# A change to a kernel

A Trainium2 kernel in Tile for eight cores. Each change is traced through the code before it is run; then its result is given, and at the end why.

## The inputs

From the reference program:

~~~python
D_MODEL = 2048
BATCH = 1
SEQ = 512
DEPTH = 1
N_META = 16
D_MIX = D_MODEL
ATTN_WIDTH = D_MIX // 2
MLSTM_WIDTH = D_MIX - ATTN_WIDTH
ATTN_HEAD_DIM = 64
ATTN_HEADS = ATTN_WIDTH // (2 * ATTN_HEAD_DIM)
ATTN_V_DIM = 2 * ATTN_HEAD_DIM
ROPE_THETA = 10000.0
Q_BLOCK = 128
PAD_LEN = Q_BLOCK - N_META
MLSTM_HEADS = 4
MLSTM_V_DIM = MLSTM_WIDTH // MLSTM_HEADS
MLSTM_QK_DIM = MLSTM_V_DIM // 2
MLSTM_CHUNK = 64
CONV_WIDTH = 4
FORGET_BIAS_INIT = 3.0
PEER_HEADS = 8
PEER_N_KEYS = 128
PEER_N_EXPERTS = PEER_N_KEYS * PEER_N_KEYS
PEER_SUB_DIM = 128
PEER_KEY_DIM = 2 * PEER_SUB_DIM
PEER_TOPK = 16
PEER_TOK_BLOCK = 128
EPS = 1e-6
NEG = -1e30
IN_SIZES = (
    ATTN_HEADS * 2 * ATTN_HEAD_DIM,
    ATTN_HEADS * 2 * ATTN_HEAD_DIM,
    ATTN_HEADS * ATTN_V_DIM,
    MLSTM_HEADS * MLSTM_QK_DIM,
    MLSTM_HEADS * MLSTM_QK_DIM,
    MLSTM_HEADS * MLSTM_V_DIM,
    MLSTM_HEADS * MLSTM_V_DIM,
    MLSTM_HEADS,
    MLSTM_HEADS,
)
IN_COLS = sum(IN_SIZES)
def setup_float32(seed: int = 0) -> dict:
    key = jax.random.key(0)
    ks = jax.random.split(key, 18)
    f32 = jnp.float32
    nrm = lambda k, shape, scale: scale * jax.random.normal(k, shape, f32)
    return {
        'x': nrm(ks[0], (BATCH, SEQ, D_MODEL), 1.0),
        'meta_tokens': nrm(ks[1], (N_META, D_MODEL), 1.0),
        'norm_mix_w': 1.0 + nrm(ks[2], (DEPTH, D_MODEL), 0.02),
        'w_in': nrm(ks[3], (DEPTH, D_MODEL, IN_COLS), D_MODEL ** -0.5),
        'attn_lambda_qk': nrm(ks[4], (DEPTH, 4, ATTN_HEAD_DIM), 0.1),
        'attn_subln_w': 1.0 + nrm(ks[5], (DEPTH, ATTN_V_DIM), 0.02),
        'mlstm_conv_w': nrm(ks[6], (DEPTH, CONV_WIDTH, 2 * MLSTM_HEADS * MLSTM_QK_DIM), CONV_WIDTH ** -0.5),
        'mlstm_conv_b': nrm(ks[7], (DEPTH, 2 * MLSTM_HEADS * MLSTM_QK_DIM), 0.02),
        'mlstm_i_b': nrm(ks[8], (DEPTH, MLSTM_HEADS), 0.1),
        'mlstm_f_b': FORGET_BIAS_INIT + nrm(ks[9], (DEPTH, MLSTM_HEADS), 0.5),
        'mlstm_norm_w': 1.0 + nrm(ks[10], (DEPTH, MLSTM_WIDTH), 0.02),
        'w_out': nrm(ks[11], (DEPTH, D_MIX, D_MODEL), D_MIX ** -0.5),
        'norm_ffn_w': 1.0 + nrm(ks[12], (DEPTH, D_MODEL), 0.02),
        'peer_w_q': nrm(ks[13], (DEPTH, D_MODEL, PEER_HEADS * PEER_KEY_DIM), D_MODEL ** -0.5),
        'peer_sub_keys': nrm(ks[14], (DEPTH, PEER_HEADS, 2, PEER_N_KEYS, PEER_SUB_DIM), PEER_SUB_DIM ** -0.5),
        'peer_u': nrm(ks[15], (DEPTH, PEER_N_EXPERTS, D_MODEL), D_MODEL ** -0.5),
        'peer_v': nrm(ks[16], (DEPTH, PEER_N_EXPERTS, D_MODEL), D_MODEL ** -0.5),
        'norm_final_w': 1.0 + nrm(ks[17], (D_MODEL,), 0.02),
    }
def setup_float32(seed=0):
    import zlib
    import numpy as np
    out = dict(_drawn_inputs(seed))
    spreads = {}
    factors = {'norm_mix_w': 2.743,
     'attn_lambda_qk': 8.0,
     'attn_subln_w': 5.126,
     'mlstm_conv_b': 8.0,
     'mlstm_i_b': 64.0,
     'mlstm_norm_w': 8.0,
     'norm_ffn_w': 8.0,
     'peer_w_q': 6.42,
     'peer_sub_keys': 6.43,
     'peer_u': 7.066,
     'peer_v': 6.408,
     'norm_final_w': 8.004}
    for name, (base, spread) in spreads.items():
        noise = np.random.default_rng([zlib.crc32(name.encode()), seed]).standard_normal(out[name].shape)
        drawn = base * np.exp(spread * noise) if base else spread * noise
        out[name] = __import__('jax').numpy.asarray(drawn.astype(out[name].dtype))
    for name, factor in factors.items():
        out[name] = (out[name] * factor).astype(out[name].dtype)
    return out
def setup_inputs():
    return {k: jnp.asarray(v).astype(jnp.bfloat16) for k, v in setup_float32(0).items()}
~~~

## The kernel

This version passes the check below. Parts that the changes do not touch are left out, as marked.

~~~python
from contextlib import ExitStack
import numpy as np
import concourse.bass as bass
import concourse.tile as tile
from concourse import mybir
from concourse.kernels.custom_comms.mesh import (
    tile_mesh_allgather_device,
    tile_mesh_alltoall_device,
    tile_mesh_reducescatter_device,
)
F = mybir.dt.float32
B = mybir.dt.bfloat16
H = mybir.dt.float16
U32 = mybir.dt.uint32
AF = mybir.ActivationFunctionType
ALU = mybir.AluOpType
AX = mybir.AxisListType
RG = [list(range(8))]
EPS = 1e-6
ALL = ("core_a", "core_b", "hbm")
def input_shard_spec():
    return {
        "peer_w_q": (None, None, ALL),
        "peer_sub_keys": (None, ALL, None, None, None),
        "peer_u": (None, ALL, None),
        "peer_v": (None, ALL, None),
        "mlstm_norm_w": (None, ALL),
        "mlstm_i_b": (None, ("core_a", "core_b")),
        "mlstm_f_b": (None, ("core_a", "core_b")),
    }
def _tables():
# ... lines 32 to 45 left out
    lut = np.tile(np.arange(16, dtype=np.float32)[None, :], (16, 1)).reshape(1, 256).repeat(128, 0)
# ... lines 47 to 52 left out
def kernel(tc, ins, outs, dbg=None):
    nc = tc.nc
    te, ve, se, ge, sy = nc.tensor, nc.vector, nc.scalar, nc.gpsimd, nc.sync
# ... lines 56 to 58 left out
    x1d = nc.dram_tensor("x1d", [64, 2048], H)
    z1d = nc.dram_tensor("z1d", [8, 528], F)
    pid = nc.partition_id()
    hd = pid // 2
    AO, BO, CO = 0, 65536, 131072
    NB = {"z": 3, "tp": 2, "at": 3}
    with (
        tc.tile_pool(name="big", bufs=1) as big,
        tc.tile_pool(name="ps", bufs=1, space=bass.MemoryType.PSUM) as psp,
    ):
        cnt = [0]
        def sb(name, shape, dt, off):
            cnt[0] += 1
            return big.tile(list(shape), dt, name=name, offset=off, tag=f"{name}_{cnt[0]}")
        def ps(kind, dt=F):
            n = 512 if dt == F else 1024
            cnt[0] += 1
            return psp.tile([128, n], dt, name=f"ps{cnt[0]}", tag=kind, bufs=NB[kind])
        alt = [0]
        def acc():
            alt[0] += 1
            return ps("z" if alt[0] % 2 else "at")
        cur = [0]
        def bump(name, shape, dt):
            n = int(np.prod(shape[1:])) * mybir.dt.size(dt)
            n = (n + 31) // 32 * 32
            t = sb(name, shape, dt, cur[0])
            cur[0] += n
            return t
        def rsqrt(dst, src, scale):
            se.activation(dst, src, AF.Sqrt, bias=epsT[0:dst.shape[0]], scale=scale)
            ve.reciprocal(dst, dst)
        C2 = CO + 12288
        TOP = 212800
        PERS = TOP - 4608
        cur[0] = PERS
        identF = bump("identF", [128, 128], F)
        identB = bump("identB", [128, 128], B)
# ... lines 97 to 100 left out
        vT = bump("vT", [128, 48], F)
        cmB = bump("cmB", [128, 128], B)
        lut = bump("lut", [128, 256], F)
        epsT = bump("epsT", [128, 1], F)
# ... lines 105 to 107 left out
        def tiny(name, n, dt=F):
            return bump(name, [128, n], dt)
        winQ = sb("winQ", [128, 16, 256], B, AO)
        X = sb("X", [128, 2, 16, 528], H, AO + 8448)
# ... lines 112 to 114 left out
        ZA = sb("ZA", [8, 528], F, AO + 46592)
# ... lines 116 to 122 left out
        vecA = sb("vecA", [16, 128], B, BO + 20480)
        vec = sb("vec", [48, 128], B, BO + 20736)
        ftmp = sb("ftmp", [128, 128], F, BO + 21248)
        xmt = sb("xmt", [128, 16, 16], F, BO + 21760)
        cur[0] = C2
        rsbc = bump("rsbc", [128, 528], F)
        rcos = bump("rcos", [128, 528], F)
# ... lines 130 to 138 left out
        rowS = bump("rowS", [1, 528], F)
        rowM = sb("rowM", [1, 528], F, C2 + 4224)
        rowI = bump("rowI", [1, 528], F)
        R = sb("R", [33, 528], F, C2 + 2112)
        onesN = bump("onesN", [1, 128], F)
        dg = [sb(f"dg{i}", [128, 5, 128], B, BO + 22784 + 1280 * i) for i in range(2)]
        rsl = bump("rsl", [128, 2, 8], F)
        rsh = bump("rsh", [128, 8], B)
        prq = bump("prq", [128, 2, 4], F)
        vmhi = bump("vmhi", [128, 5, 258], H)
        vmlo = bump("vmlo", [128, 5, 256], H)
        osig = bump("osig", [128, 4, 128], F)
        subw = bump("subw", [128, 128], F)
        subB = bump("subB", [128, 128], B)
        mnw = bump("mnw", [128, 128], B)
        m16 = mpre[:, 0:528]
        Pt = [bump(f"P{i}", [128, 2, 528], H) for i in range(2)]
        At = [bump(f"A{i}", [128, 528], H) for i in range(4)]
        ATt = [bump(f"AT{i}", [128, 5, 128], H) for i in range(4)]
        Wt = [bump(f"W{i}", [128, 512], F) for i in range(2)]
        dgm = bump("dgm", [128, 4, 128], F)
        SW = bump("SW", [128, 5, 512], H)
        mix = bump("mix", [128, 4, 260], F)
        junk = bump("junk", [128, 512], B)
        gb = bump("gb", [1, 4], F)
        gbB = bump("gbB", [1, 4], B)
        ssqp = bump("ssqp", [128, 5, 4], F)
        rs5 = tiny("rs5", 8)
        nrs = tiny("nrs", 8)
        ccol = tiny("ccol", 8)
        emt = tiny("emt", 4)
        lam = tiny("lam", 4)
        ssa = tiny("ssa", 4)
        mxs = [[tiny(f"mx{t}{c}", 4) for c in range(2)] for t in range(4)]
        Zs = [tiny(f"Z{t}", 8) for t in range(4)]
        rzs = [tiny(f"rz{t}", 2) for t in range(4)]
        dens = [tiny(f"den{t}", 1) for t in range(4)]
        assert cur[0] <= PERS, (cur[0] - PERS)
        x2 = ins["x"][0]
        x3 = x2.rearrange("(t p) d -> p t d", p=128)
        w2 = ins["w_in"][0].rearrange("(k p) c -> p k c", p=128)
        cw = ins["mlstm_conv_w"][0]
        se.dma_start(identF[:], d_f[:, 1184:1312])
        se.dma_start(vecA[:], ins["norm_mix_w"][0].rearrange("(k p) -> k p", p=128))
        for p in range(4):
            sy.dma_start(xnp[p][:], x3[:, :, p * 512:(p + 1) * 512])
            kk = slice(p * 4, p * 4 + 4)
            sy.dma_start(winQ[:, kk, 0:128], w2[:, kk, bass.ds(pid * 128, 128)])
            sy.dma_start(winQ[:, kk, 128:256], w2[:, kk, bass.ds(1024 + pid * 128, 128)])
        sy.dma_start(xm[:], ins["meta_tokens"][:, :])
        sy.dma_start(winG[:], w2[:, :, 6144:6152])
        sy.dma_start(rcos[:], d_f[:, 0:528])
        sy.dma_start(rsin[:], d_f[:, 528:1056])
        sy.dma_start(rotF[:], d_f[:, 1056:1184])
        sy.dma_start(gbB[:, 0:1], ins["mlstm_i_b"][:, :])
        sy.dma_start(gbB[:, 1:2], ins["mlstm_f_b"][:, :])
        sy.dma_start(vec[0:16], ins["norm_ffn_w"][0].rearrange("(k p) -> k p", p=128))
        mcol = (pid % 2) * 512 + hd * 128
        sy.dma_start(vec[16:20], cw[:, bass.ds(mcol, 128)])
        sy.dma_start(vec[20:21], ins["mlstm_conv_b"][:, bass.ds(mcol, 128)])
        sy.dma_start(ftmp[:], d_f[:, 1504:1632])
        sy.dma_start(cmT[:], d_f[:, 1888:2016])
        sy.dma_start(lamt[:], ins["attn_lambda_qk"][:, :, :].flatten().partition_broadcast(128))
        sy.dma_start(subB[:], ins["attn_subln_w"][0].partition_broadcast(128))
        sy.dma_start(mnw[:], ins["mlstm_norm_w"][0].partition_broadcast(128))
        sy.dma_start(blk[:], d_f[:, 1376:1504])
        sy.dma_start(lut[:], d_f[:, 1632:1888])
        for tile_, lst in ((winM, ((3072 + mcol, 0),)),
                           (winN, ((2048 + pid * 128, 0), (4096 + pid * 128, 128), (5120 + pid * 128, 256)))):
            for src, dst in lst:
                for hf in range(2):
                    kk = slice(hf * 8, hf * 8 + 8)
                    sy.dma_start(tile_[:, kk, dst:dst + 128], w2[:, kk, bass.ds(src, 128)])
        ve.tensor_copy(identB[:], identF[:])
        pv = ps("tp", B)
        te.transpose(pv[:, 0:16], vecA[:], identB[0:16, 0:16])
        ve.tensor_copy(vT[:, 0:16], pv[:, 0:16])
        ve.tensor_copy(identH[:], identF[:])
        ve.memset(onesF[:], 1.0)
        ve.memset(onesB[:], 1.0)
        ve.memset(epsT[:], EPS)
        ve.memset(ssqp[:], 0.0)
        se.activation(rsl[:, 0, 0:1], epsT[:], AF.Sqrt)
        ve.memset(onesN[:], -1.0)
        ge.memset(vmhi[:, 4], 0.0)
        ge.memset(vmlo[:, 4], 0.0)
        ge.memset(vmhi[:, :, 256:258], 1.0)
        ge.memset(SW[:, 4], 0.0)
        for i in range(4):
            ge.memset(ATt[i][:, 4], 0.0)
        ge.memset(mpre[:, 0:3], 0.0)
        ge.memset(mix[:, :, 257:260], 0.0)
        def xtrans(k):
            p, kk = divmod(k, 4)
            px = ps("tp", B)
            for t in range(4):
                te.transpose(px[:, t * 128:t * 128 + 128], xnp[p][:, t, kk * 128:(kk + 1) * 128], identB[:])
            se.activation(xhi[:, k, 16:528], px[:, 0:512], AF.Copy, scale=vT[:, k:k + 1])
            ve.scalar_tensor_tensor(xlo[:, k, 16:528], px[:, 0:512], vT[:, k:k + 1], xhi[:, k, 16:528], ALU.mult, ALU.subtract)
            t = kk
            se.activation(junk[:], xnp[p][:, t], AF.Square, accum_out=ssqp[:, t, p:p + 1])
        def metatrans():
            pxm = ps("at", B)
            for k in range(16):
                te.transpose(pxm[:, k * 16:k * 16 + 16], xm[:, k * 128:(k + 1) * 128], identB[0:16, 0:16])
            ve.tensor_tensor(xmt[:], pxm[:, 0:256].rearrange("p (k t) -> p k t", k=16), vT[:, 0:16, None].to_broadcast([128, 16, 16]), ALU.mult)
            ve.tensor_copy(xhi[:, :, 0:16], xmt[:])
            ve.tensor_tensor(xlo[:, :, 0:16], xmt[:], xhi[:, :, 0:16], ALU.subtract)
        def vectrans():
            pv = ps("at", B)
            te.transpose(pv[:, 0:21], vec[0:21, :], identB[0:21, 0:21])
            ve.tensor_copy(vT[:, 16:37], pv[:, 0:21])
            for j in range(4):
                ge.tensor_scalar(diag[:, j], identF[:], vT[:, 32 + j:33 + j], None, ALU.mult)
            ge.tensor_copy(gb[:, 0:1], gbB[:, 0:1])
            ge.tensor_scalar(gb[:, 1:2], gbB[:, 1:2], -1.0, None, ALU.mult)
            ge.tensor_scalar(nrs[:, 5:6], vT[:, 36:37], 0.5, None, ALU.mult)
            ge.tensor_copy(cmB[:], ftmp[:])
            ge.tensor_copy(rotH[:], rotF[:])
        order = ExitStack()
        order.enter_context(tc.manual_schedule(engines={mybir.EngineType.PE, mybir.EngineType.Activation, mybir.EngineType.DVE}))
        zq, zk = ps("z"), ps("z")
        xtrans(0)
        for k in range(17):
# ... lines 263 to 268 left out
            if 9 <= k < 13:
                xp = xm[:, (k - 9) * 512:(k - 8) * 512]
                ve.scalar_tensor_tensor(Wt[0][0:16], xp, 1.0, xp, ALU.mult, ALU.mult, accum_out=ssqp[0:16, 4, k - 9:k - 8])
            for off, z in ((0, zq), (128, zk)):
                if k < 16:
                    te.matmul(z[:], winQ[:, k, off:off + 128], xhi[:, k, 16:528], start=k == 0, stop=False)
                if k > 0:
                    te.matmul(z[:], winQ[:, k - 1, off:off + 128], xlo[:, k - 1, 16:528], start=False, stop=k == 16)
        wout = [sb(f"wout{k}", [128, 2048], B, BO + 4096 * k) for k in range(16)]
        wo = ins["w_out"][0].rearrange("(k p) c -> k p c", p=128)
        scrB = tiny("scrB", 16, H)
        uslot = [4, 5, 6, 7, 8, 9, 12, 13, 10, 11, 14, 15, 0, 1, 2, 3]
# ... lines 281 to 285 left out
        def uload(e):
            us = sb(f"us{e}", [128, 2048], B, stage[e])
            sy.dma_start(us[:], u3[e])
            uss[e] = us
        def wload(ks):
            for k in ks:
                sy.dma_start(wout[k][:], wo[k])
        rot = [0]
        def utrans(e, engs, out=True):
            us, pus = uss.pop(e), []
            for hf in range(2):
                rot[0] += 1
                pu = ps(("z", "at")[rot[0] % 2], B)
                for k in range(8):
                    kk = hf * 8 + k
                    te.transpose(pu[:, k * 128:(k + 1) * 128], us[:, kk * 128:(kk + 1) * 128], identB[:])
                pus.append(pu)
            def evac():
                for hf in range(2):
                    dst = uT[e][:, hf * 8:hf * 8 + 8]
                    src = pus[hf][:].rearrange("p (k e) -> p k e", k=8)
                    if engs[hf] == "a":
                        se.copy(dst, src)
                    else:
                        ve.tensor_copy(dst, src)
            if out:
                evac()
            return evac
# ... lines 314 to 316 left out
        banks, po, pns, nvs = {}, [], {}, {}
        def raw(t):
            q = lambda c: qr[c * 64:c * 64 + 64, 16 + t * 128:144 + t * 128]
            k = lambda c, lo, hi: kr[c * 64:c * 64 + 64, lo:hi]
            n = 144 + t * 128
            for c in range(2):
                banks[t, c] = ps("at")
                if t == 3:
                    banks[3, 2 + c] = ps("tp" if c else "at")
            for c in range(2):
                b, o = (banks[3, 2 + c], 128) if t == 3 else (banks[t, c], n)
                te.matmul(b[:, o - 128:o], identB[:], cmB[:], start=True, stop=False)
            for c in range(2):
                if t == 3:
                    te.matmul(banks[3, 2 + c][:, 0:128], q(c), k(c, 400, 528), start=False, stop=True)
                else:
                    te.matmul(banks[t, c][:, n - 128:n], q(c), k(c, n - 128, n), start=False, stop=False)
                    te.matmul(banks[t, c][:, 0:n - 128], q(c), k(c, 0, n - 128), start=False, stop=True)
            if t == 3:
                for c in range(2):
                    te.matmul(banks[3, c][:, 0:400], q(c), k(c, 0, 400), start=True, stop=True)
                    nv(0, 8 * c, 8 * c + 8)
        def pieces(t, c):
            if t < 3:
                return [(0, 144 + t * 128, banks[t, c][:, 0:144 + t * 128])]
            return [(0, 400, banks[3, c][:, 0:400]), (400, 528, banks[3, 2 + c][:, 0:128])]
        def soft(t):
            for c in range(2):
                mx = mxs[t][c]
                for si, (lo, hi, src) in enumerate(pieces(t, c)):
                    ve.tensor_reduce(mx[:, si:si + 1], src, AX.X, ALU.max)
                if t == 3:
                    ve.tensor_tensor(mx[:, 0:1], mx[:, 0:1], mx[:, 1:2], ALU.max)
                ve.tensor_tensor(mx[:, 2:3], mx[:, 0:1], prq[:, 1, t:t + 1], ALU.mult)
                for si, (lo, hi, src) in enumerate(pieces(t, c)):
                    se.activation(Pt[t % 2][:, c, lo:hi], src, AF.Exp, bias=mx[:, 2:3], scale=prq[:, 0, t:t + 1],
                                  accum_out=Zs[t][:, 2 * c + si:2 * c + si + 1])
        def attn(t):
            P, Z, rz = Pt[t % 2], Zs[t], rzs[t]
            if t == 3:
                ve.tensor_tensor(Z[:, 0:4:2], Z[:, 0:4:2], Z[:, 1:4:2], ALU.add)
            ve.reciprocal(rz[:], Z[:, 0:4:2])
            ve.tensor_tensor(rz[:, 1:2], rz[:, 1:2], neglam, ALU.mult)
            n = 144 + t * 128
            ve.tensor_scalar(P[:, 1, 0:n], P[:, 1, 0:n], rz[:, 1:2], None, ALU.mult)
            ve.scalar_tensor_tensor(At[t][:, 0:n], P[:, 0, 0:n], rz[:, 0:1], P[:, 1, 0:n], ALU.mult, ALU.add)
        def atrans(t):
            A_, AT = At[t], ATt[t]
            pt = ps("tp", H)
            te.transpose(pt[:, 512:640], A_[:, 0:128], identH[:])
            for j in range(t + 1):
                te.transpose(pt[:, j * 128:(j + 1) * 128], A_[:, 16 + j * 128:144 + j * 128], identH[:])
            se.copy(AT[0:16, 4], pt[0:16, 512:640])
            se.copy(AT[:, 0:t + 1], pt[:, 0:t * 128 + 128].rearrange("p (j q) -> p j q", q=128))
        def pvmm(t):
            if not po:
                po.append(ps("z"))
            ts_ = slice(t * 128, (t + 1) * 128)
            AT = ATt[t]
            for n_, j in enumerate([4] + list(range(t + 1))):
                te.matmul(po[0][:, ts_], AT[:, j], vmhi[:, j, 0:128], start=n_ == 0, stop=False)
                te.matmul(po[0][:, ts_], AT[:, j], vmlo[:, j, 0:128], start=False, stop=n_ == t + 1)
            se.activation(junk[:, 0:128], po[0][:, ts_], AF.Square, accum_out=ssa[:, t:t + 1])
        def nv(t, k0=0, k1=16):
            if not k0:
                nvs[t] = ps("z")
            a = nvs[t]
            w = slice(0, 128) if t == 4 else slice(16 + t * 128, 144 + t * 128)
            n = 256 if t == 4 else 384
            for k in range(k0, k1):
                te.matmul(a[:, 0:n], xhi[:, k, w], winN[:, k, 0:n], start=k == 0, stop=k == 15)
        def nvout(t):
            n, a = 16 if t == 4 else 128, nvs[t]
            rr = rs5[0:n, t:t + 1]
            se.activation(vmhi[0:n, t, 0:256], a[0:n, 0:256], AF.Copy, scale=rr)
            if t < 4:
                se.activation(osig[:, t], a[:, 256:384], AF.Tanh, scale=nrs[:, t:t + 1])
            ve.scalar_tensor_tensor(vmlo[0:n, t], a[0:n, 0:256], rr, vmhi[0:n, t, 0:256], ALU.mult, ALU.subtract)
            if t < 4:
                ve.scalar_tensor_tensor(osig[:, t], osig[:, t], 1.0, mnw[:], ALU.add, ALU.mult)
        def swdims(st):
            return (16, 0) if st == 4 else (128, st * 128)
        def wexp(st):
            ns, c0 = swdims(st)
            N, W, bias = 512 - c0, (Wt[0], Wt[1], zr[1], zr[0], zt[1])[st], ccol[0:ns, st:st + 1]
            if st == 4:
                se.activation(W[0:16, 0:512], rsbc[0:16, 16:528], AF.Exp, bias=bias)
            else:
                se.activation(W[:, 0:128], dgm[:, st], AF.Exp, bias=bias)
                if N > 128:
                    se.activation(W[:, 128:N], rsbc[:, c0 + 144:528], AF.Exp, bias=bias)
        def swtile(st):
            ns, c0 = swdims(st)
            N, W = 512 - c0, (Wt[0], Wt[1], zr[1], zr[0], zt[1])[st]
            pq = ps("tp")
            kcol = slice(0, 128) if st == 4 else slice(16 + c0, 144 + c0)
            te.matmul(pq[:, 0:N], mAll[:, bass.ds(2 * hd + 1, 1), kcol].rearrange("p o n -> p (o n)"),
                      mAll[:, bass.ds(2 * hd, 1), 16 + c0:528].rearrange("p o n -> p (o n)"), start=True, stop=True)
            ve.scalar_tensor_tensor(SW[0:ns, st, c0:512], pq[0:ns, 0:N], 0.25 * 128.0 ** -0.5, W[0:ns, 0:N], ALU.mult, ALU.mult)
        def numer(t):
            pns[t] = pn = ps("at")
            ts_ = slice(t * 128, (t + 1) * 128)
            for n_, s in enumerate([4] + list(range(t + 1))):
                te.matmul(pn[:, 0:129], SW[:, s, ts_], vmhi[:, s, 128:257], start=n_ == 0, stop=False)
                te.matmul(pn[:, 0:128], SW[:, s, ts_], vmlo[:, s, 128:256], start=False, stop=n_ == t + 1)
        def mixout(t):
            pn, den = pns[t], dens[t]
            ve.tensor_scalar(den[:], pn[:, 128:129], -1.0, emt[:, t:t + 1], ALU.mult, ALU.max)
            ve.tensor_tensor(den[:], den[:], pn[:, 128:129], ALU.max)
            ve.reciprocal(den[:], den[:])
            se.activation(junk[:, 128:256], pn[:, 0:128], AF.Square, scale=den[:], accum_out=mix[:, t, 256:257])
            ve.scalar_tensor_tensor(mix[:, t, 128:256], pn[:, 0:128], den[:], osig[:, t], ALU.mult, ALU.mult)
        ve.tensor_reduce(rs5[:, 0:5], ssqp[:], AX.X, ALU.add)
        rsqrt(rs5[:, 0:5], rs5[:, 0:5], 1.0 / 2048)
        pgx, km, pb = ps("tp"), ps("at"), ps("tp")
        mpa, prot = ps("z"), [ps("at"), ps("at")]
        mpb = ps("at")
        mine = bass.ds(pid * 64 + 16, 64)
        def mproj(lo, hi):
            for k in range(lo, hi):
                te.matmul(mpa[:], winM[:, k], xhi[:, k, 16:528], start=k == 0, stop=k == 15)
        for k in range(16):
            te.matmul(pgx[0:8, 0:128], winG[:, k], X[:, :, k, mine], start=k == 0, stop=False)
        for k in range(16):
            te.matmul(pgx[0:8, 128:160], winG[:, k], X[:, :, k, 0:16], start=False, stop=k == 15)
        for k in range(16):
            te.matmul(km[:, 0:32], winQ[:, k, 128:256], X[:, :, k, 0:16], start=k == 0, stop=k == 15)
        for i, z in ((0, zq), (1, zk)):
            se.copy(Pt[i][:, 0, 16:528], z[:])
        ve.tensor_copy(rsh[:, 0:5], rs5[:, 0:5])
        for i, sc in enumerate((0.125, -0.125)):
            ve.tensor_scalar(prq[:, i], rs5[:, 0:4], sc, None, ALU.mult)
        ve.tensor_copy(rsl[:, 0, 0:5], rsh[:, 0:5])
        ve.tensor_scalar(nrs[:, 0:4], rs5[:, 0:4], 0.5, None, ALU.mult)
        ve.scalar_tensor_tensor(Pt[0][:, 1, 16:528], zq[:], 1.0, Pt[0][:, 0, 16:528], ALU.mult, ALU.subtract)
        ve.tensor_tensor(rsl[:, 1, 0:5], rs5[:, 0:5], rsl[:, 0, 0:5], ALU.subtract)
        ge.tensor_tensor(dg[1][:], identB[:, None, :].to_broadcast([128, 5, 128]), rsl[:, 1, 0:5, None].to_broadcast([128, 5, 128]), ALU.mult)
        ve.tensor_reduce(Zg[:], pgx[0:8, 0:128].rearrange("p (i t) -> p t i", i=2), AX.X, ALU.add)
        tile_mesh_allgather_device(tc, ZA[:, 16:528].rearrange("p (r t) -> p r t", r=8), Zg[:], "R p t -> S p R t", replica_groups=RG)
        ve.scalar_tensor_tensor(Pt[1][:, 1, 16:528], zk[:], 1.0, Pt[1][:, 0, 16:528], ALU.mult, ALU.subtract)
        ve.tensor_reduce(ZA[:, 0:16], pgx[0:8, 128:160].rearrange("p (i t) -> p t i", i=2), AX.X, ALU.add)
        sy.dma_start(z1d[:], ZA[:])
        hold = sy.dma_start(rowS[:], z1d[bass.ds(4 + hd, 1), :])
# ... lines 460 to 480 left out
        for i, n0 in ((0, 16), (1, 0)):
# ... lines 482 to 516 left out
        for o, src in ((slice(16, 528), ca[:]), (slice(0, 16), cb[:, 0:16])):
# ... lines 518 to 521 left out
        hold = sy.dma_start(scrB[0:1, :], mAll[0:1, 7, 512:528])
        with tc.issue_after(hold.ins):
            uload(3)
            wload(range(3, 11))
            for e in range(4, 7):
                uload(e)
        raw(2)
        nv(1)
        ve.tensor_tensor_scan(rowI[:], rowC, rowC, -3.0e38, ALU.max, ALU.max)
        ve.tensor_tensor(R[32:33, :], rowM[:], rowI[:], ALU.subtract)
        nvout(0)
        soft(2)
        Mb = ps("z")
        te.matmul(Mb[:], onesN[0:1, :], rowI[:, 16:528], start=True, stop=True)
        atrans(3)
        nv(2)
        ve.tensor_tensor(dgm[:], Mb[:].rearrange("p (j t) -> p j t", j=4), cmT[:, None, :].to_broadcast([128, 4, 128]), ALU.add)
        se.copy(rsbc[:, 16:528], Mb[:])
        pc = ps("tp")
        p3 = pc[:, 0:165].rearrange("p (t c) -> p t c", t=5)
        for t in range(5):
            sl = slice(0, 128) if t == 4 else slice(16 + t * 128, 144 + t * 128)
            te.matmul(p3[:, t], R[:, sl], identF[0:33, 0:33], start=t == 0, stop=t == 4)
        raw(1)
        attn(2)
        atrans(2)
        nvout(1)
        ve.tensor_copy(ccol[:, 0:4], p3[:, 0:4, 0])
        ve.tensor_copy(ccol[0:16, 4:5], p3[0:16, 4, 0:1])
        ve.tensor_scalar(emt[:], p3[:, 0:4, 32], 85.0, None, ALU.min)
        wexp(4)
        wexp(0)
        nv(4)
        soft(1)
        nvout(2)
        nvout(4)
        swtile(4)
        swtile(0)
        raw(0)
        wexp(1)
        wexp(2)
        wexp(3)
        nv(3)
        attn(1)
        soft(0)
        atrans(1)
        swtile(1)
        attn(0)
        nvout(3)
        se.activation(emt[:], emt[:], AF.Exp)
        se.activation(lam[:, 0:1], Zs[3][:, 0:1], AF.Sqrt)
        numer(0)
        pvmm(2)
        swtile(2)
        mixout(0)
        atrans(0)
        swtile(3)
        numer(1)
        pvmm(1)
        mixout(1)
        numer(2)
        pvmm(3)
        ve.tensor_scalar(subw[:], subB[:], 0.8, None, ALU.mult)
        def attout(a, b):
            se.activation(ssa[:, a:b], ssa[:, a:b], AF.Sqrt, bias=epsT[:], scale=1.0 / 128)
            ve.reciprocal(ssa[:, a:b], ssa[:, a:b])
            for t in range(a, b):
                ve.scalar_tensor_tensor(mix[:, t, 0:128], po[0][:, t * 128:(t + 1) * 128], ssa[:, t:t + 1], subw[:], ALU.mult, ALU.mult)
        mixout(2)
        pvmm(0)
        attout(1, 4)
        numer(3)
        attout(0, 1)
        mixout(3)
        mixr = sb("mixr", [64, 8, 260], F, C2 + 4096)
        mixT = sb("mixT", [128, 16, 128], H, C2 + 12416)
        xpad = sb("xpad", [128, 2048], B, C2)
        x1T = sb("x1T", [128, 16, 64], F, C2 + 16512)
        t1 = sb("t1", [128, 16, 64], F, C2 + 20608)
        lob = [sb(f"lob{i}", [128, 4, 64], F, C2 + 24704 + 1024 * i) for i in range(2)]
        sq = sb("sq", [128, 16, 64], B, C2 + 26752)
        own = sb("own", [128, 16, 64], H, C2 + 28800)
        x1h = sb("x1h", [128, 16, 64], H, C2 + 30848)
        wq = sb("wq", [128, 16, 256], B, C2 + 32896)
        h2 = [sb(f"h2{i}", [128, 8, 8, 64], H, C2 + 41088 + 8192 * i) for i in range(2)]
        x1n = sb("x1n", [64, 2048], H, C2 + 57472)
        keyT = sb("keyT", [128, 2, 128], F, C2 + 61568)
        keyN = sb("keyN", [128, 2, 128], B, C2 + 62592)
        rsm = sb("rsm", [64, 4], F, C2 + 64128)
        scr = sb("scr", [1, 16], F, C2 + 64416)
        scr2 = sb("scr2", [1, 16], H, C2 + 64480)
        rsv = sb("rsv", [128, 64], F, C2 + 64160)
        ge.memset(xpad[64:128], 0.0)
        xr = x2.rearrange("(a r j) d -> r a j d", r=8, j=16)
        for aa in range(4):
            sy.dma_start(xpad[aa * 16:(aa + 1) * 16], xr[bass.ds(pid, 1), aa].rearrange("r j d -> (r j) d"))
        tile_mesh_alltoall_device(tc, mixr[:], mix[:], "R (S j) a f -> S (a j) R f", replica_groups=RG)
        hold = sy.dma_start(scr[:], mixr[0:1, 7, 0:16])
        with tc.issue_after(hold.ins):
            wload(range(11, 12))
        for e in range(6):
            utrans(e, "av")
        def mixtrans(hf):
            pm_ = ps("at")
            for r in range(8):
                te.transpose(pm_[:, r * 64:(r + 1) * 64], mixr[:, r, hf * 128:(hf + 1) * 128], identF[0:64, 0:64])
            src = pm_[:].rearrange("p (k t) -> p k t", k=8)
            hi = mixT[:, hf * 8:hf * 8 + 8, 0:64]
            se.copy(hi, src)
            ve.tensor_tensor(mixT[:, hf * 8:hf * 8 + 8, 64:128], src, hi, ALU.subtract)
        pss = ps("tp")
        mixtrans(0)
        utrans(6, "av")
        with tc.issue_after(hold.ins):
            wload(range(12, 16))
            sy.dma_start(keyN[:], ins["peer_sub_keys"][0, 0].rearrange("s n d -> n s d"))
            for e in range(7, 14):
                uload(e)
            sy.dma_start(wq[:], ins["peer_w_q"][0].rearrange("(k p) c -> p k c", p=128))
        ve.tensor_tensor(rsm[:], mixr[:, 0::2, 256], mixr[:, 1::2, 256], ALU.add)
        rsqrt(rsm[:], rsm[:], 1.0 / 256)
        for h in range(4):
            blk_ = mixr[:, 2 * h:2 * h + 2, 128:256]
            if h % 2:
                se.activation(blk_, blk_, AF.Copy, scale=rsm[:, h:h + 1])
            else:
                ve.tensor_scalar(blk_, blk_, rsm[:, h:h + 1], None, ALU.mult)
        pws = [ps("at"), ps("z"), ps("z"), ps("z")]
        for k0 in (0, 8):
            for g in range(4):
                pw = pws[g]
                gs = slice(g * 4, g * 4 + 4)
                for c4 in range(4):
                    c = g * 4 + c4
                    o = slice(c4 * 128, c4 * 128 + 128)
                    for k in range(k0, k0 + 8):
                        te.matmul(pw[:, o], wout[k][:, c * 128:(c + 1) * 128], mixT[:, k], start=k == 0 and c4 == 0, stop=False)
                    if k0:
                        te.matmul(pw[:, c4 * 128:c4 * 128 + 64], xpad[:, c * 128:(c + 1) * 128], identB[:, 0:64], start=False, stop=c4 == 3)
                if not k0:
                    if g == 1:
                        mixtrans(1)
                    continue
                if g:
                    for c4 in range(4):
                        c = g * 4 - 4 + c4
                        te.matmul(pss[:, 0:64], onesB[:], sq[:, c], start=c == 0, stop=False)
                pv4 = pw[:].rearrange("p (c h t) -> p c h t", c=4, h=2)
                se.copy(lob[g % 2][:], pv4[:, :, 1])
                ve.tensor_tensor(x1T[:, gs], pv4[:, :, 0], lob[g % 2][:], ALU.add)
                se.activation(sq[:, gs], x1T[:, gs], AF.Square)
                ve.tensor_tensor(t1[:, gs], x1T[:, gs], vT[:, 16 + g * 4:20 + g * 4, None].to_broadcast([128, 4, 64]), ALU.mult)
                se.copy(x1h[:, gs], x1T[:, gs])
        last = utrans(7, "av", False)
# ... lines 676 to 682 left out
        with tc.collective(replica_groups=RG, shared_outs=[h2[0][:], h2[1][:]], sems=2) as cc:
            for i in range(2):
                cc.remote_dma_broadcast_einops(h2[i][:], own[:, i * 8:i * 8 + 8], remote_sem=cc.sems[i], repeat="R p k t -> S p R k t")
            for i in range(2):
                cc.wait_inc(cc.sems[i], 16, acquire=[h2[i][:]])
        last()
        for e in range(8, 12):
            utrans(e, "av")
        for hf in range(2):
# ... lines 692 to 728 left out
        hold = sy.dma_start(scr2[:], h2[1][0:1, 7, 7, 0:16])
# ... lines 730 to 734 left out
        def h2k(k):
            return h2v[k // 8][:, k % 8]
# ... lines 737 to 743 left out
        def u_mm(e):
            pa = acc()
            for k in range(16):
                te.matmul(pa[:], uT[e][:, k], h2k(k), start=k == 0, stop=k == 15)
            se.activation(Aact[:, e], pa[:], AF.Gelu)
        for hf in range(2):
# ... lines 750 to 755 left out
        NEGB = -3.0e38
# ... lines 757 to 790 left out
        def exchange(pr):
            for tt in range(2):
                pp = ps("tp")
                for c in range(3):
                    te.transpose(pp[0:16, c * 128:(c + 1) * 128], pck[:, tt, c], identF[:])
                se.copy(rt[:, :, :, tt].rearrange("k s c j -> k c s j"), pp[0:16, 0:384].rearrange("k (c s j) -> k c s j", c=3, s=8))
            tile_mesh_alltoall_device(tc, rta[pr][:].rearrange("p c a j -> p (c a j)"), rt[:].rearrange("k s c a j -> k s (c a j)"),
                                      "R k S f -> S (R k) f", replica_groups=RG)
# ... lines 799 to 811 left out
        def gmul(t, e0, e1):
            a = Aact[:, e0:e1, t * 128:(t + 1) * 128].rearrange("p e (r j) -> p e r j", j=16)
            g = Gs[t][:].rearrange("p r (i j) -> p i r j", j=16)
            ve.tensor_tensor(a, a, g[:, e0:e1], ALU.mult)
# ... lines 816 to 845 left out
        ysb = [sb(f"ysb{t}", [128, 2048], B, O0 + 4096 * t) for t in range(4)]
        fin = [sb(f"fin{t}", [128, 8, 256], B, AO + 4096 * t) for t in range(4)]
        O1 = AO + 16384
        rsx = [sb(f"rsx{t}", [128, 256], B, O1 + 512 * t) for t in range(4)]
# ... lines 850 to 866 left out
        def final_a(t):
            ve.tensor_tensor(fo[t][:], rsx[t][:], x1r[:, t], ALU.add)
            s1 = s12[t][:, 0:1]
            se.activation(jk2[:], fo[t][:], AF.Square, accum_out=s1)
        def final_b(t):
            s1, s2 = s12[t][:, 0:1], s12[t][:, 1:2]
            pf2 = ps("tp")
            te.matmul(pf2[:, 0:1], (blk3 if t == 3 else blk)[:], s1, start=True, stop=True)
            rsqrt(s2, pf2[:, 0:1], 1.0 / 2048)
            ve.scalar_tensor_tensor(fb[t][:], fo[t][:], s2, (wfin3 if t == 3 else wfin)[:], ALU.mult, ALU.mult)
            if t < 3:
                tile_mesh_allgather_device(tc, fin[t][:], fb[t][:], "R p n -> S p R n", replica_groups=RG)
                sy.dma_start(og[t], fin[t][:])
            else:
                parts = [fin[t][:, 2 * h:2 * h + 2] for h in range(4)]
                with tc.collective(replica_groups=RG, shared_outs=parts, sems=4) as cc:
                    incs = [cc.remote_dma_broadcast_einops(parts[h], fb[t][h * 32:h * 32 + 32], remote_sem=cc.sems[h],
                                                           repeat="R (g j) n -> S (R j) g n", sizes=dict(g=2)) for h in range(4)]
                    for h in range(4):
                        cc.wait_inc(cc.sems[h], incs[h], acquire=[parts[h]])
                for h in range(4):
                    (sy if h % 2 else se).dma_start(outs[0][0, 384:512, h * 512:(h + 1) * 512], parts[h].rearrange("p r n -> p (r n)"))
        with tc.manual_schedule(engines={mybir.EngineType.PE, mybir.EngineType.Activation, mybir.EngineType.DVE}):
            se.activation(s12[0][:, 2:3], epsT[:], AF.Sqrt)
            for t in range(4):
                for n in range(4):
                    py = acc()
                    for e in range(16):
                        te.matmul(py[:], Aact[:, e, t * 128:(t + 1) * 128], vS[e][:, n * 512:(n + 1) * 512], start=e == 0, stop=e == 15)
                        if n == 1 and t and e == 11:
                            final_a(t - 1)
                            final_b(t - 1)
                    se.copy(ysb[t][:, n * 512:(n + 1) * 512], py[:])
                    if n == 0 and t < 3:
                        gmul(t + 1, 0, 16)
                    if t == 3 and n:
                        n0 = 0 if n == 1 else n
                        tile_mesh_reducescatter_device(tc, rsx[t][n0 * 32:(n + 1) * 32], ysb[t][:, n0 * 512:(n + 1) * 512],
                                                       "R (S j) (g n) -> S (g j) n", dict(g=2 * (n + 1 - n0)), replica_groups=RG)
                if t < 3:
                    tile_mesh_reducescatter_device(tc, rsx[t][:], ysb[t][:], "R (S j) (g n) -> S (j g) n", dict(g=8), replica_groups=RG)
            final_a(3)
            final_b(3)
~~~

## The check

Each version is built for the chip and then run in the instruction-level simulator with its race detector on. The run must end, and the outputs must be finite and agree with the reference within bounds. A version can fail by a data race, a semaphore race, a deadlock, NaN or inf, wrong values, a read of memory that it has not written, or a refusal by the build. The simulator fills memory that was never written with NaN and refuses most reads of bytes that still belong to an earlier tile. Tile gives a tile its slot at its first write; tiles of one tag take their slots in the order in which the code first writes them, while other ready work may be reordered; a deadlock over slots is found when the kernel is built.

## Change 1, to the kernel above

~~~diff
--- before.py
+++ after.py
@@ -148,8 +148,6 @@
         vmhi = bump("vmhi", [128, 5, 258], H)
         vmlo = bump("vmlo", [128, 5, 256], H)
         osig = bump("osig", [128, 4, 128], F)
-        subw = bump("subw", [128, 128], F)
-        subB = bump("subB", [128, 128], B)
         mnw = bump("mnw", [128, 128], B)
         m16 = mpre[:, 0:528]
         Pt = [bump(f"P{i}", [128, 2, 528], H) for i in range(2)]
@@ -158,7 +156,8 @@
         Wt = [bump(f"W{i}", [128, 512], F) for i in range(2)]
         dgm = bump("dgm", [128, 4, 128], F)
         SW = bump("SW", [128, 5, 512], H)
-        mix = bump("mix", [128, 4, 260], F)
+        mixA = bump("mixA", [128, 4, 130], F)
+        mixB = bump("mixB", [128, 4, 130], F)
         junk = bump("junk", [128, 512], B)
         gb = bump("gb", [1, 4], F)
         gbB = bump("gbB", [1, 4], B)
@@ -199,7 +198,7 @@
         sy.dma_start(ftmp[:], d_f[:, 1504:1632])
         sy.dma_start(cmT[:], d_f[:, 1888:2016])
         sy.dma_start(lamt[:], ins["attn_lambda_qk"][:, :, :].flatten().partition_broadcast(128))
-        sy.dma_start(subB[:], ins["attn_subln_w"][0].partition_broadcast(128))
+        sy.dma_start(vec[21:22], ins["attn_subln_w"][:, :])
         sy.dma_start(mnw[:], ins["mlstm_norm_w"][0].partition_broadcast(128))
         sy.dma_start(blk[:], d_f[:, 1376:1504])
         sy.dma_start(lut[:], d_f[:, 1632:1888])
@@ -222,12 +221,14 @@
         ve.memset(onesN[:], -1.0)
         ge.memset(vmhi[:, 4], 0.0)
         ge.memset(vmlo[:, 4], 0.0)
-        ge.memset(vmhi[:, :, 256:258], 1.0)
+        ge.memset(vmhi[:, :, 256:257], 1.0)
+        ge.memset(vmhi[:, :, 257:258], -1.0)
         ge.memset(SW[:, 4], 0.0)
         for i in range(4):
             ge.memset(ATt[i][:, 4], 0.0)
         ge.memset(mpre[:, 0:3], 0.0)
-        ge.memset(mix[:, :, 257:260], 0.0)
+        ge.memset(mixA[:, :, 129:130], 0.0)
+        ge.memset(mixB[:, :, 129:130], 0.0)
         def xtrans(k):
             p, kk = divmod(k, 4)
             px = ps("tp", B)
@@ -246,8 +247,9 @@
             ve.tensor_tensor(xlo[:, :, 0:16], xmt[:], xhi[:, :, 0:16], ALU.subtract)
         def vectrans():
             pv = ps("at", B)
-            te.transpose(pv[:, 0:21], vec[0:21, :], identB[0:21, 0:21])
-            ve.tensor_copy(vT[:, 16:37], pv[:, 0:21])
+            te.transpose(pv[:, 0:22], vec[0:22, :], identB[0:22, 0:22])
+            ve.tensor_copy(vT[:, 16:38], pv[:, 0:22])
+            ge.tensor_scalar(vT[:, 38:39], vT[:, 37:38], 0.8, None, ALU.mult)
             for j in range(4):
                 ge.tensor_scalar(diag[:, j], identF[:], vT[:, 32 + j:33 + j], None, ALU.mult)
             ge.tensor_copy(gb[:, 0:1], gbB[:, 0:1])
@@ -376,7 +378,8 @@
             for n_, j in enumerate([4] + list(range(t + 1))):
                 te.matmul(po[0][:, ts_], AT[:, j], vmhi[:, j, 0:128], start=n_ == 0, stop=False)
                 te.matmul(po[0][:, ts_], AT[:, j], vmlo[:, j, 0:128], start=False, stop=n_ == t + 1)
-            se.activation(junk[:, 0:128], po[0][:, ts_], AF.Square, accum_out=ssa[:, t:t + 1])
+            se.activation(junk[:, 0:128], po[0][:, ts_], AF.Square, accum_out=mixA[:, t, 128:129])
+            se.copy(mixA[:, t, 0:128], po[0][:, ts_])
         def nv(t, k0=0, k1=16):
             if not k0:
                 nvs[t] = ps("z")
@@ -385,15 +388,19 @@
             n = 256 if t == 4 else 384
             for k in range(k0, k1):
                 te.matmul(a[:, 0:n], xhi[:, k, w], winN[:, k, 0:n], start=k == 0, stop=k == 15)
-        def nvout(t):
+        def nvout(t, dve=False):
             n, a = 16 if t == 4 else 128, nvs[t]
             rr = rs5[0:n, t:t + 1]
-            se.activation(vmhi[0:n, t, 0:256], a[0:n, 0:256], AF.Copy, scale=rr)
+            if dve:
+                ve.tensor_scalar(vmhi[0:n, t, 0:256], a[0:n, 0:256], rr, None, ALU.mult)
+            else:
+                se.activation(vmhi[0:n, t, 0:256], a[0:n, 0:256], AF.Copy, scale=rr)
             if t < 4:
                 se.activation(osig[:, t], a[:, 256:384], AF.Tanh, scale=nrs[:, t:t + 1])
             ve.scalar_tensor_tensor(vmlo[0:n, t], a[0:n, 0:256], rr, vmhi[0:n, t, 0:256], ALU.mult, ALU.subtract)
             if t < 4:
-                ve.scalar_tensor_tensor(osig[:, t], osig[:, t], 1.0, mnw[:], ALU.add, ALU.mult)
+                ge.tensor_scalar(osig[:, t], osig[:, t], 1.0, None, ALU.add)
+                ge.tensor_tensor(osig[:, t], osig[:, t], mnw[:], ALU.mult)
         def swdims(st):
             return (16, 0) if st == 4 else (128, st * 128)
         def wexp(st):
@@ -417,15 +424,14 @@
             pns[t] = pn = ps("at")
             ts_ = slice(t * 128, (t + 1) * 128)
             for n_, s in enumerate([4] + list(range(t + 1))):
-                te.matmul(pn[:, 0:129], SW[:, s, ts_], vmhi[:, s, 128:257], start=n_ == 0, stop=False)
+                te.matmul(pn[:, 0:130], SW[:, s, ts_], vmhi[:, s, 128:258], start=n_ == 0, stop=False)
                 te.matmul(pn[:, 0:128], SW[:, s, ts_], vmlo[:, s, 128:256], start=False, stop=n_ == t + 1)
         def mixout(t):
             pn, den = pns[t], dens[t]
-            ve.tensor_scalar(den[:], pn[:, 128:129], -1.0, emt[:, t:t + 1], ALU.mult, ALU.max)
-            ve.tensor_tensor(den[:], den[:], pn[:, 128:129], ALU.max)
+            ve.scalar_tensor_tensor(den[:], pn[:, 128:129], emt[:, t:t + 1], pn[:, 129:130], ALU.max, ALU.max)
             ve.reciprocal(den[:], den[:])
-            se.activation(junk[:, 128:256], pn[:, 0:128], AF.Square, scale=den[:], accum_out=mix[:, t, 256:257])
-            ve.scalar_tensor_tensor(mix[:, t, 128:256], pn[:, 0:128], den[:], osig[:, t], ALU.mult, ALU.mult)
+            se.activation(junk[:, 128:256], pn[:, 0:128], AF.Square, scale=den[:], accum_out=ssa[:, t:t + 1])
+            ve.scalar_tensor_tensor(mixB[:, t, 0:128], pn[:, 0:128], den[:], osig[:, t], ALU.mult, ALU.mult)
         ve.tensor_reduce(rs5[:, 0:5], ssqp[:], AX.X, ALU.add)
         rsqrt(rs5[:, 0:5], rs5[:, 0:5], 1.0 / 2048)
         pgx, km, pb = ps("tp"), ps("at"), ps("tp")
@@ -553,47 +559,42 @@
         wexp(0)
         nv(4)
         soft(1)
-        nvout(2)
-        nvout(4)
+        nv(3, 0, 6)
+        nvout(2, True)
+        se.activation(emt[:], emt[:], AF.Exp)
+        wexp(1)
+        nvout(4, True)
         swtile(4)
+        raw(0)
+        soft(0)
         swtile(0)
-        raw(0)
-        wexp(1)
+        nv(3, 6, 16)
+        attn(1)
         wexp(2)
         wexp(3)
-        nv(3)
-        attn(1)
-        soft(0)
         atrans(1)
         swtile(1)
+        nvout(3)
         attn(0)
-        nvout(3)
-        se.activation(emt[:], emt[:], AF.Exp)
-        se.activation(lam[:, 0:1], Zs[3][:, 0:1], AF.Sqrt)
         numer(0)
         pvmm(2)
         swtile(2)
+        atrans(0)
         mixout(0)
-        atrans(0)
-        swtile(3)
         numer(1)
         pvmm(1)
+        swtile(3)
         mixout(1)
+        pvmm(3)
         numer(2)
-        pvmm(3)
-        ve.tensor_scalar(subw[:], subB[:], 0.8, None, ALU.mult)
-        def attout(a, b):
-            se.activation(ssa[:, a:b], ssa[:, a:b], AF.Sqrt, bias=epsT[:], scale=1.0 / 128)
-            ve.reciprocal(ssa[:, a:b], ssa[:, a:b])
-            for t in range(a, b):
-                ve.scalar_tensor_tensor(mix[:, t, 0:128], po[0][:, t * 128:(t + 1) * 128], ssa[:, t:t + 1], subw[:], ALU.mult, ALU.mult)
+        pvmm(0)
         mixout(2)
-        pvmm(0)
-        attout(1, 4)
         numer(3)
-        attout(0, 1)
         mixout(3)
-        mixr = sb("mixr", [64, 8, 260], F, C2 + 4096)
+        se.copy(mixB[:, :, 128:129], ssa[:, :, None])
+        se.activation(lam[:, 0:1], Zs[3][:, 0:1], AF.Sqrt)
+        mixrA = sb("mixrA", [64, 8, 130], F, C2 + 4096)
+        mixrB = sb("mixrB", [64, 8, 130], F, C2 + 8256)
         mixT = sb("mixT", [128, 16, 128], H, C2 + 12416)
         xpad = sb("xpad", [128, 2048], B, C2)
         x1T = sb("x1T", [128, 16, 64], F, C2 + 16512)
@@ -611,24 +612,42 @@
         scr = sb("scr", [1, 16], F, C2 + 64416)
         scr2 = sb("scr2", [1, 16], H, C2 + 64480)
         rsv = sb("rsv", [128, 64], F, C2 + 64160)
+        rsa = sb("rsa", [64, 8], F, C2 + 64512)
+        assert C2 + 64544 <= PERS
         ge.memset(xpad[64:128], 0.0)
         xr = x2.rearrange("(a r j) d -> r a j d", r=8, j=16)
         for aa in range(4):
             sy.dma_start(xpad[aa * 16:(aa + 1) * 16], xr[bass.ds(pid, 1), aa].rearrange("r j d -> (r j) d"))
-        tile_mesh_alltoall_device(tc, mixr[:], mix[:], "R (S j) a f -> S (a j) R f", replica_groups=RG)
-        hold = sy.dma_start(scr[:], mixr[0:1, 7, 0:16])
+        with tc.collective(replica_groups=RG, shared_outs=[mixrA[:], mixrB[:]], sems=2) as cc:
+            incs = [cc.remote_dma_broadcast_einops(o[:], m[:], remote_sem=cc.sems[i], rearrange="R (S j) a f -> S (a j) R f")
+                    for i, (o, m) in enumerate(((mixrA, mixA), (mixrB, mixB)))]
+            for i, o in enumerate((mixrA, mixrB)):
+                cc.wait_inc(cc.sems[i], incs[i], acquire=[o[:]])
+        hold = sy.dma_start(scr[:], mixrB[0:1, 7, 0:16])
         with tc.issue_after(hold.ins):
             wload(range(11, 12))
-        for e in range(6):
+        for e in range(4):
+            utrans(e, "av")
+        rsqrt(rsa[:], mixrA[:, :, 128], 1.0 / 128)
+        for r in range(8):
+            if r % 3 == 2:
+                se.activation(mixrA[:, r, 0:128], mixrA[:, r, 0:128], AF.Copy, scale=rsa[:, r:r + 1])
+            else:
+                ve.tensor_scalar(mixrA[:, r, 0:128], mixrA[:, r, 0:128], rsa[:, r:r + 1], None, ALU.mult)
+        for e in range(4, 6):
             utrans(e, "av")
         def mixtrans(hf):
             pm_ = ps("at")
             for r in range(8):
-                te.transpose(pm_[:, r * 64:(r + 1) * 64], mixr[:, r, hf * 128:(hf + 1) * 128], identF[0:64, 0:64])
+                te.transpose(pm_[:, r * 64:(r + 1) * 64], (mixrB if hf else mixrA)[:, r, 0:128], identF[0:64, 0:64])
             src = pm_[:].rearrange("p (k t) -> p k t", k=8)
-            hi = mixT[:, hf * 8:hf * 8 + 8, 0:64]
-            se.copy(hi, src)
-            ve.tensor_tensor(mixT[:, hf * 8:hf * 8 + 8, 64:128], src, hi, ALU.subtract)
+            hi, lo = mixT[:, hf * 8:hf * 8 + 8, 0:64], mixT[:, hf * 8:hf * 8 + 8, 64:128]
+            if hf:
+                se.copy(hi, src)
+                ve.tensor_tensor(lo, src, hi, ALU.subtract)
+            else:
+                se.activation(hi, src, AF.Copy, scale=vT[:, 38:39])
+                ve.scalar_tensor_tensor(lo, src, vT[:, 38:39], hi, ALU.mult, ALU.subtract)
         pss = ps("tp")
         mixtrans(0)
         utrans(6, "av")
@@ -638,10 +657,10 @@
             for e in range(7, 14):
                 uload(e)
             sy.dma_start(wq[:], ins["peer_w_q"][0].rearrange("(k p) c -> p k c", p=128))
-        ve.tensor_tensor(rsm[:], mixr[:, 0::2, 256], mixr[:, 1::2, 256], ALU.add)
+        ve.tensor_tensor(rsm[:], mixrB[:, 0::2, 128], mixrB[:, 1::2, 128], ALU.add)
         rsqrt(rsm[:], rsm[:], 1.0 / 256)
         for h in range(4):
-            blk_ = mixr[:, 2 * h:2 * h + 2, 128:256]
+            blk_ = mixrB[:, 2 * h:2 * h + 2, 0:128]
             if h % 2:
                 se.activation(blk_, blk_, AF.Copy, scale=rsm[:, h:h + 1])
             else:
@@ -896,13 +915,16 @@
                         if n == 1 and t and e == 11:
                             final_a(t - 1)
                             final_b(t - 1)
-                    se.copy(ysb[t][:, n * 512:(n + 1) * 512], py[:])
+                    if t == 3 and n == 3:
+                        se.copy(ysb[t][:, 1536:1792], py[:, 0:256])
+                        ve.tensor_copy(ysb[t][:, 1792:2048], py[:, 256:512])
+                    else:
+                        se.copy(ysb[t][:, n * 512:(n + 1) * 512], py[:])
                     if n == 0 and t < 3:
                         gmul(t + 1, 0, 16)
-                    if t == 3 and n:
-                        n0 = 0 if n == 1 else n
-                        tile_mesh_reducescatter_device(tc, rsx[t][n0 * 32:(n + 1) * 32], ysb[t][:, n0 * 512:(n + 1) * 512],
-                                                       "R (S j) (g n) -> S (g j) n", dict(g=2 * (n + 1 - n0)), replica_groups=RG)
+                    if t == 3 and n % 2:
+                        tile_mesh_reducescatter_device(tc, rsx[t][n * 32 - 32:(n + 1) * 32], ysb[t][:, n * 512 - 512:(n + 1) * 512],
+                                                       "R (S j) (g n) -> S (g j) n", dict(g=4), replica_groups=RG)
                 if t < 3:
                     tile_mesh_reducescatter_device(tc, rsx[t][:], ysb[t][:], "R (S j) (g n) -> S (j g) n", dict(g=8), replica_groups=RG)
             final_a(3)
~~~

### Trace

1. Hunks in order.
   - `subw` and `subB` go. `mix` [128,4,260] becomes `mixA` and `mixB` [128,4,130].
   - `attn_subln_w` goes to `vec[21:22]`. `vmhi` column 257 becomes -1. The pad memsets move to column 129.
   - `vectrans` handles 22 rows and adds `vT[:, 38:39]`.
   - `pvmm` writes `mixA`. `nvout` gains `dve`, and its `osig` tail moves to GpSimd.
   - `numer` spans 130 columns. `mixout` fuses the denominator, and `ssa` now holds the mLSTM squares.
   - The phase order changes: `nv(3)` is split, `soft(0)` and `wexp(1)` come earlier, and `attout` goes.
   - `mixrA`, `mixrB` and `rsa` are new. One collective with two semaphores replaces the all-to-all.
   - The attention norm moves to the receiver, and its weight to `mixtrans(0)`.
   - The last `ysb` copy is split. The t=3 reduce-scatter runs twice instead of three times.

2. Space. `mixA` plus `mixB` is 2×2080 = 4160 bytes, the old `mix`; 512+256 bytes are freed. `mixrA` is C2+4096 to 8256; `mixrB` ends at 12416, where `mixT` starts. `scr2` ends at 64512 and `rsa` at 64544. PERS − C2 = 208192 − 143360 = 64832, so the new assert holds by 288 bytes.

3. Is the subln weight written before it is read? The DMA fills `vec[21:22]`; the transpose reads `vec[0:22, :]` with a 22×22 identity; `ve.tensor_copy(vT[:, 16:38], pv[:, 0:22])` fills column 37; GpSimd makes column 38 from it. `vT` has 48 columns. The printed readers use 16 to 36, so nothing collides there; users in omitted lines are not visible.

4. Does moving the norm preserve the values? The old value was po · rs · 0.8w. Now the sender ships po and its square sum in column 128. `rsqrt(rsa[:], mixrA[:, :, 128], 1.0 / 128)` gives one factor per token and head, and row r is scaled by `rsa[:, r:r + 1]`. After the transpose, partition is feature, so `vT[:, 38:39]` is the right per-feature factor for both hi and lo. The algebra is the same.

5. Are all transmitted bytes written? `mixA`: 0:128 by copy, 128 by `accum_out`, 129 by memset. `mixB`: 0:128 in `mixout`, 128 by `se.copy(mixB[:, :, 128:129], ssa[:, :, None])` after `mixout(3)`, 129 by memset. No NaN leaves.

6. "z" slots (3). The order is nv0, ca, nv1, Mb, nv2, nv4, nv3, po. Could nv3, now first written before `nvout(2, True)`, lack a slot? nv2 takes the slot of nv0, freed by `nvout(0)`. nv4 takes Mb's, whose readers (the `dgm` add and the `rsbc` copy) precede `nvout(1)` on their queues, and nv3 takes nv1's, freed by `nvout(1)`. For po, nv2's is freed by `nvout(2, True)`. `nv(3, 6, 16)` skips allocation because k0 is 6, and its `start` is false. No cycle.

7. "at" slots (3). raw(2) takes two and raw(1) two. raw(0) needs raw(2)'s second bank and one from raw(1); `soft(2)` and `soft(1)` are both earlier. numer(3) needs numer(0)'s bank, and `mixout(0)` comes earlier on DVE and ACT. Closed.

8. "tp" slots (2). The order is atrans3, pc, atrans2, swtile4, swtile0, atrans1, swtile1, swtile2, atrans0, swtile3. Each waits at most until the bank two back, and those before it, are free. For atrans0 that is swtile1, whose DVE read precedes `attn(0)`. For swtile3 it is swtile2, read on DVE before `mixout(0)`. numer(3) needs `SW[3]`, and that DVE write sits before `mixout(1)`. Nothing waits on a later instruction of its own queue.

9. Moved reads. `soft(0)` writes `Pt[0]`; its previous reader `attn(2)` is earlier. `attn(1)` uses `Pt[1]`. `emt` is written before `wexp(4)` and exponentiated before any `mixout`. `wexp(1)` uses `Wt[1]`, apart from the `Wt[0]` of tile 0. The GpSimd `osig` pair touches only SBUF and each core's own partitions; Tile orders it after Tanh and before `mixout`.

10. `mixout`: `ve.scalar_tensor_tensor(den[:], pn[:, 128:129], emt[:, t:t + 1], pn[:, 129:130], ALU.max, ALU.max)`. Both tensor inputs are in PSUM. The Trainium skill (PSUM) says VectorE takes at most one such input and that a second is read as zeros, with no error. Printed code elsewhere copies to `lob` before adding two PSUM halves. So this operand breaks a hardware rule.

11. What would follow? With both inputs read, den = max(n, emt, −n), the old value, since column 257 is −1 wherever column 256 is 1. With zeros, den = max(n, emt, 0), too small when n is negative and |n| exceeds `emt`. But den is one positive scalar per token and head, the same on both cores of a head. The receiver divides by the RMS over their 256 values, from squares taken with the same den. It cancels except against EPS, and a smaller den makes EPS matter less. Overflow would need an extremely small `emt`. Wrong values beyond the bound therefore do not follow easily; a refusal by the builder remains possible but no printed line shows one.

12. Collective. Each send has `cc.sems[i]`, and its wait uses the returned `incs[i]` and acquires that output, as the last gather does. Two in-flight streams have two semaphores, which matches the skill's DMA rule. The mapping "R (S j) a f -> S (a j) R f" gives 64 partitions, 8 sources and 130 columns. `hold` reads `mixrB` after its wait.

13. Receiver order. utrans(0..3), the scaling, utrans(4..5), then `mixtrans(0)`. The scaling waits for the peers' sends. `rsm` reads column 128 of `mixrB`; rows 2h and 2h+1 pair as before.

14. Tail. For n=1, rows 0:64 and columns 0:1024; for n=3, rows 64:128 and columns 1024:2048; g=4 with 16 tokens gives 64 rows. Row order is unchanged. In the split copy ACT and DVE read one bank, which Tile serializes; columns 1536:1792 and 1792:2048 cover the piece.

15. Weighing. Slots, bytes, waits and algebra close. The riskiest new access is the double PSUM read in `mixout`. Its value is right if both inputs are read, and nearly cancels in `rsqrt(rsm[:], rsm[:], 1.0 / 256)` if not. A pass is forecast, with a build refusal of that operand as the main rival.

Verdict before the run: it passes the check (chance of passing: 64 in 100).

### Result

The version was refused by the build.

~~~text
ValueError: I-1007: both tensor inputs of this Vector instruction are in PSUM, and the engine takes the second as zeros. Copy one of them to SBUF first
I-1007 was traced at kernel.py:484
~~~

## Trying a fix

Step 10 found it: `pn[:, 128:129]` and `pn[:, 129:130]` in `mixout` are the two PSUM inputs of I-1007. Line 484 does not match the diff's numbering (431); likely an offset, since no other changed instruction has two. A repair must give each instruction one.

~~~diff
--- before.py
+++ after.py
@@ -429,5 +429,6 @@
         def mixout(t):
             pn, den = pns[t], dens[t]
-            ve.scalar_tensor_tensor(den[:], pn[:, 128:129], emt[:, t:t + 1], pn[:, 129:130], ALU.max, ALU.max)
+            ve.tensor_scalar(den[:], pn[:, 129:130], emt[:, t:t + 1], None, ALU.max)
+            ve.tensor_tensor(den[:], den[:], pn[:, 128:129], ALU.max)
             ve.reciprocal(den[:], den[:])
             se.activation(junk[:, 128:256], pn[:, 0:128], AF.Square, scale=den[:], accum_out=ssa[:, t:t + 1])
~~~

Each instruction now reads one PSUM tensor; `emt` and `den` lie in SBUF, and the result is still max(n, emt, -n). No tile, byte or slot is added, and DVE keeps the order that steps 6 to 8 found free of cycles. The refusal came while the kernel was being built, so scheduling, the new collective and the values have not yet run; a fault hidden there is the remaining risk. Chance of passing: 80 in 100.

The patched version passed the check.

The run confirms that at most one PSUM tensor per instruction removes the refusal, and that the rest of the change passes with it; it was not run on a chip, and no hunk was tested alone. The patch cures the fault: the -1 column, `mixA`, `mixB` and the new order stay. It gives up the fused maximum, so `mixout` again has two instructions there. The offset offered for line 484 remains a guess, but the patch alters only this maximum, and with it the refusal is gone, so the refused instruction is this one.

## Why change 1 failed

The deciding rule stands in the Trainium skill (PSUM): a Vector instruction may take at most one tensor input from PSUM, and a pointer scalar does not count. In the changed `mixout` the `emt` operand is the pointer scalar, so both slices of `pn` are tensor inputs.

The old `mixout` was protected by its form: `tensor_scalar` took the one slice of `pn`, then `tensor_tensor` took `den` from SBUF and `pn` from PSUM.

On a chip. The build refuses this version, so no program exists and nothing reaches a chip.

The trace in hindsight. Step 10 was right in its conclusion "this operand breaks a hardware rule". Step 11 went wrong by trading that finding for a question of values. It reasoned that a smaller `den` cancels in the receiver's norm, and left refusal as merely possible because "no printed line shows one". It thereby took it as likelier that the builder lets an illegal operand through, though the check lists a refusal by the build among the failures. No run tested that cancellation. Step 15 named refusal as the main rival but carried the same weighing into a forecast of a pass.

The printed code pointed the other way: the removed pair of instructions kept `den` in SBUF for the second maximum, and `se.copy(lob[g % 2][:], pv4[:, :, 1])` moves one half out of PSUM before `ve.tensor_tensor` adds the other.

Step 3 was incomplete where it gave columns 16 to 36 as those that the printed readers of `vT` use: `xtrans` and `metatrans` also read columns 0 to 15. Its conclusion stands, since the new columns 37 and 38 lie outside both ranges. The recount of space (288 bytes spare) holds, and so does the finding that the "z", "at" and "tp" slots close without a cycle. The patched version keeps those hunks unchanged and passed.

To carry over. When a change gives a Vector instruction a PSUM operand, by fusing or otherwise, count the instruction's tensor inputs in PSUM, from one tile or several, leaving out pointer scalars and the inputs of the `MATCH_VALUE_LOAD` pairs; two of them call for a forecast of refusal, even where the numbers might survive the second being read as zeros.
